# A change to a kernel

A Trainium2 kernel in raw Bass. Each change is traced through the code before it is run; then its result is given, and at the end why.

## The inputs

From the reference program:

~~~python
D_MODEL = 1024
BATCH = 1
SEQ = 256
DEPTH = 2
HEAD_DIM = 64
N_HEADS_A = D_MODEL // (2 * HEAD_DIM)
N_HEADS_B = D_MODEL // (2 * HEAD_DIM)
N_HEADS_C = D_MODEL // (2 * HEAD_DIM)
A_WIDTH = N_HEADS_A * HEAD_DIM
B_WIDTH = N_HEADS_B * HEAD_DIM
HYB_IN = 3 * A_WIDTH + 3 * B_WIDTH + N_HEADS_B
DIFF_QK = 2 * N_HEADS_C * HEAD_DIM
DIFF_V = N_HEADS_C * 2 * HEAD_DIM
D_FF = 2816
CONV_WIDTH = 3
ROPE_THETA = 10000.0
DILATED_PATTERNS = ((128, 1), (512, 4), (2048, 16))
BLOCK_Q = 128
NORM_EPS = 1e-6
SUBLN_EPS = 1e-5
N_EVEN = (DEPTH + 1) // 2
N_ODD = DEPTH // 2
CHUNK = 64
Q_BLOCK = 128
EPS = 1e-6
A_HEADS = 8
A_NOPE = 64
A_ROPE = 32
A_VDIM = 64
A_QLORA = 256
A_KVLORA = 128
B_HEADS = 4
B_DIM = 64
POOL_WINDOWS = (2, 4, 8, 16)
POOL_CH = 64
A_WIDTH_2 = A_HEADS * A_VDIM
B_WIDTH_2 = B_HEADS * B_DIM
C_WIDTH = len(POOL_WINDOWS) * POOL_CH
D_MIX = A_WIDTH_2 + B_WIDTH_2 + C_WIDTH
A_IN = A_QLORA + A_KVLORA + A_ROPE
B_IN = 3 * B_WIDTH_2
D_IN = A_IN + B_IN + C_WIDTH
def setup_inputs(seed=0):
    out = dict(first_inputs(seed))
    for name, value in second_inputs(seed + 1).items():
        if name != "x":
            out[name + "_2"] = value
    return out
def setup_inputs(seed=0):
    import zlib
    import numpy as np
    out = dict(_drawn_inputs(seed))
    spreads = {}
    factors = {'q_norm_g_2': 5.3,
     'kv_norm_g_2': 3.049,
     'final_g_2': 21.821,
     'pool_scale_2': 2.824,
     'b_group_2': 15.222}
    for name, (base, spread) in spreads.items():
        noise = np.random.default_rng([zlib.crc32(name.encode()), seed]).standard_normal(out[name].shape)
        drawn = base * np.exp(spread * noise) if base else spread * noise
        out[name] = __import__('jax').numpy.asarray(drawn.astype(out[name].dtype))
    for name, factor in factors.items():
        out[name] = (out[name] * factor).astype(out[name].dtype)
    return out
~~~

## The kernel

This version passes the check below. Parts that the changes do not touch are left out, as marked.

~~~python
import math
import numpy as np
import concourse.bass as bass
from concourse import mybir
from contextlib import ExitStack
F32 = mybir.dt.float32
F32R = mybir.dt.float32r
ALU = mybir.AluOpType
ACT = mybir.ActivationFunctionType
AX = mybir.AxisListType
P = 128
S = 256
NT = S // P
D = 1024
KT = D // P
HD = 64
DFF = 2816
FT = DFF // P
NFB = FT // 2
# ... lines 20 to 26 left out
AHEAD = 2
# ... lines 28 to 31 left out
MLA_QK = 96
MLA_SCALE = float(MLA_QK) ** -0.5
G0W, G1W, G2W = 416, 512, 512
C_FB = 0
C_HYB = 1
C_HYB_OUT = C_HYB + 12
C_FFN = [C_HYB_OUT + 4, 0]
C_DIFF = C_FFN[0] + 3 * NFB
# ... lines 40 to 55 left out
SMALL, SMALL_N = _columns([
# ... lines 57 to 59 left out
CONST, CONST_N = _columns([
# ... lines 61 to 65 left out
MLA_BANKS = (2, 0)
# ... lines 67 to 69 left out
T_L0, T_L0O, T_F0, T_L1, T_L1O, T_F1 = range(6)
def t_layer(l, j):
    return 6 + 4 * l + j
def build(nc, x, stream, small, const, fgain, out):
    es = ExitStack()
    with es:
# ... lines 76 to 88 left out
        qT = sb("qT", [P, 8, S])
        kT = sb("kT", [P, 8, S])
# ... lines 91 to 97 left out
        sm = sb("scores_masked", [P, 2, 384])
        probs = sb("probs", [P, 4, 384])
        pr, prT = probs[:, 0:2, :], probs[:, 2:4, :]
# ... lines 101 to 103 left out
        zm, sw = sb("stick_z", [P, 4, 384]), probs
        mla_tok = (qk_tok[:, :, 0:384], c_tok)
# ... lines 106 to 141 left out
        B = [es.enter_context(nc.psum_tensor(f"bank{i}", [P, 512], F32)) for i in range(8)]
# ... lines 143 to 152 left out
        qk_tok_ready, qk_tr, qkT_ready, v_ready = map(sem, ("qk_tok_ready", "qk_transposed", "qkT_ready", "v_ready"))
        rope_ready = sem("rope_ready")
        f_z, f_neg, f_ln, negc_ready = map(sem, ("forget_z_ready", "forget_neg_ready", "forget_ln_ready", "neg_c_ready"))
        s_done, nm_ready, p_ready, p_tr, pT_ready, pv_done, o_done = map(sem, (
# ... lines 157 to 173 left out
        z_done, na_ready, nexp_ready, ln_ready, sp_ready, cum_done, d_ready, a_ready, spv_done = map(sem, (
# ... lines 175 to 180 left out
        def cs(name, a=0, b=None):
            lo, hi = CONST[name]
            return con[:, lo + a:hi if b is None else lo + b]
        def ps(name, a=0, b=None):
            lo, hi = SMALL[name]
            return sml[:, lo + a:hi if b is None else lo + b]
        ident = cs("ident")
# ... lines 188 to 209 left out
        def _(pool):
# ... lines 211 to 228 left out
            for j in range(8):
# ... lines 230 to 232 left out
                nc.gpsimd.tensor_tensor(hrs[:, cols], msq[:, cols], cs("minus_half", 0, 2), ALU.pow).then_inc(hrs_ready, 1)
            rms()
            rms()
            for l in range(LAYERS):
# ... lines 237 to 240 left out
                nc.gpsimd.tensor_tensor(crs[:, :], msq[:, 4:8], cs("minus_half", 0, 4), ALU.pow).then_inc(c_rstd_ready, 1)
# ... lines 242 to 251 left out
        def _(act):
# ... lines 253 to 258 left out
            def split(c, off=0):
                if isinstance(off, int) and c + RING * off >= NCHUNK:
                    return
                u = c % RING
                act.wait_ge(chunk_in[u], (off + c // RING) * 16 + 16)
                if c >= RING or not isinstance(off, int):
                    act.wait_ge(chunk_used, off * RING + (c - RING + 1))
                n = WIDTH.get(c, CH) // 2
                for half in range(2):
                    cols = slice(half * n, half * n + n)
                    nc.scalar.activation(wh[:, u, cols], raw[:, u, cols], ACT.Copy).then_inc(w_high, 1)
            def rms(additions, by_half=False):
                order = [(t, half) for half in range(2) for t in range(NT)] if by_half else \
                    [(t, half) for t in range(NT) for half in range(2)]
                for i, (t, half) in enumerate(order):
# ... lines 274 to 278 left out
                    ins = nc.scalar.activation(tok[:, t, cols], h[:, t, cols], ACT.Square, scale=float(D) ** -0.5,
# ... lines 280 to 282 left out
            def high(q, dst, gain, free):
                act.wait_ge(chunk_used, free) if free else None
                nk = dst.shape[1]
                for b in range(T_BANKS[q]):
                    act.wait_ge(t_done, T_BASE[q] + b + 1)
                    for k in range(2 * b, min(2 * b + 2, nk)):
                        ins = nc.scalar.activation(dst[:, k, :], B[4 + b][:, (k % 2) * S:(k % 2) * S + S], ACT.Copy,
                                                   scale=gain(k))
                    ins.then_inc(t_high, 1)
            def one(k):
                return cs("ones", 0, 1)
            def qkT_copy(n, dst, tile, rows=P):
                for t in range(NT):
                    act.wait_ge(qk_tr, 2 * n + t + 1)
                    nc.scalar.activation(dst[0:rows, tile:tile + 4, t * P:(t + 1) * P],
                                         B[6 + t][0:rows, :].rearrange("p (a s) -> p a s", a=4), ACT.Copy)\
                        .then_inc(qkT_ready, 1)
            def copy_v(c, banks, at, src=None):
# ... lines 301 to 308 stand in the diff
                    for t, lo, hi in ((0, 0, 128), (1, 128, 384)):
                        ins = nc.scalar.activation(pr[:, a % 2, lo:hi], sm[:, a % 2, lo:hi], ACT.Exp,
                                                   bias=nmax[:, a, t:t + 1], scale=-1.0,
                                                   accum_out=den[:, a, t:t + 1])
                    ins.then_inc(p_ready, 1)
                    if between is not None:
                        between(a)
            def head_squares(a):
                if a % 2 and a >= 3:
                    j = (a - 3) // 2
                    act.wait_ge(o_done, 16 + 2 * j + 2)
                    for t in range(NT):
                        ins = nc.scalar.activation((rope_a, rope_b)[j // 4][:, t, (j % 4) * P:(j % 4 + 1) * P],
# ... lines 322 to 334 stand in the diff
            def plain(c0, n):
                for c in range(c0, c0 + n):
                    split(c + AHEAD)
            def glu(l):
                c0 = C_FFN[l]
                nc_b, nc_w = SMALL["conv_b"][0] + l * FT, SMALL["conv_w"][0] + l * 3 * FT
                def tile(f, fi, u, c, off, lookahead):
# ... lines 342 to 346 left out
                    nc.scalar.activation(conv[:, u, :], B[4 + u][:, 0:S], ACT.Identity, bias=bcol,
                                         scale=wcol).then_inc(conv_init, 1)
                    if lookahead is not None:
# ... lines 350 to 352 left out
                def high_part(fi, u, buf, free):
                    act.wait_ge(hid_ready, fi + 1)
                    if free is not None:
# ... lines 356 to 358 left out
                plain(c0, 1)
                tile(0, f0, 0, c0, 0, c0 + 1 + AHEAD)
# ... lines 361 to 363 left out
                with act.Fori(0, (NFB - 1) // 2) as i:
                    for j in range(2):
                        c = c0 + 2 + 3 * j
                        for u in range(2):
                            fi = i * 4 + (f0 + 2 + 2 * j + u)
                            f = i * 4 + (2 + 2 * j + u)
                            if u == 0:
                                split(c + AHEAD, i * 2)
                            tile(f, fi, u, c + u, i * 2, c + 1 + AHEAD if u == 0 else None)
# ... lines 373 to 375 left out
            def moe(l):
                c0 = C_LAYER[l] + C_MOE
                e0, g0 = l * NE, l * NG
                def gathered(g):
                    for b in range(2):
                        act.wait_ge(gx_done, 2 * (g0 + g) + b + 1)
                        for k in range(4 * b, 4 * b + 4):
                            ins = nc.scalar.activation(xh[:, k, (g % 2) * P:(g % 2 + 1) * P],
                                                       B[2 + b][:, (k % 4) * P:(k % 4 + 1) * P], ACT.Copy,
                                                       scale=ps("norm2_g", l * KT + k, l * KT + k + 1))
# ... lines 386 to 395 left out
                def turn(i, c, off, end=False, extra=None):
                    split(c + AHEAD, off)
                    if extra is not None:
                        extra()
                    high_part(i + e0)
                    split(c + 1 + AHEAD, off)
                    silu(i + (e0 + 1), c + 1, off)
                    if not end:
                        split(c + 2 + AHEAD, off)
# ... lines 405 to 412 left out
                nc.scalar.activation(rw[:, 13, 0:2], rw[:, 12, 0:2], ACT.Exp).then_inc(r_exp2, 1)
# ... lines 414 to 424 left out
                for g in range(NG):
# ... lines 426 to 429 left out
                    turn(EG * g + 2, c + 6, 0, False, None if end else lambda: gathered(g + 1))
                    with act.Fori(3, EG - 1 - end) as i:
                        turn(i + EG * g, c, i)
                    turn(EG * (g + 1) - 1 - end, c + 3 * (EG - 1 - end), 0, end)
# ... lines 434 to 437 left out
                split(c0 + 3 * NE - 2 + AHEAD)
                split(c0 + 3 * NE - 1 + AHEAD)
                result(NG - 1, c0 + 3 * NE - 1)
                with act.If(overflow):
                    turn_is = over_turn[l]
                    act.wait_ge(turn_is, 2)
                    for k in range(KT):
                        nc.scalar.activation(x_over[:, k, :], B[2 + k // 4][:, (k % 4) * P:(k % 4 + 1) * P], ACT.Copy,
                                             scale=ps("norm2_g", l * KT + k, l * KT + k + 1))
# ... lines 447 to 462 left out
            split(AHEAD)
            act.wait_ge(chunk_used, C_FB + 1)
            nc.scalar.activation(f_w[0], B[2][0:8, 0:S], ACT.Identity,
                                 bias=sml[0:8, SMALL["b_f"][0]:SMALL["b_f"][1]]).then_inc(f_z, 1)
            act.wait_ge(f_neg, 1)
# ... lines 468 to 474 stand in the diff
            high(T_F0, xh, lambda k: ps("ffn_g", k, k + 1), C_FFN[0])
            split(C_FFN[0] - 1 + AHEAD)
            glu(0)
            rms(2)
# ... lines 479 to 486 stand in the diff
            rms(3, True)
            high(T_F1, xh, lambda k: ps("ffn_g", KT + k, KT + k + 1), C_FFN[1])
            split(C_FFN[1] - 1 + AHEAD)
            glu(1)
            rms(4)
            for l in range(LAYERS):
# ... lines 493 to 495 left out
                plain(c0, 2)
# ... lines 497 to 502 left out
                plain(c0 + 2, 2)
# ... lines 504 to 506 left out
                plain(c0 + 4, 2)
                copy_v(c0 + 5, 0, 512)
                def stick(function, first, n, ready, done, x, **kw):
                    for i in range(first, first + n):
                        act.wait_ge(ready, 4 * l + i + 1)
                        nc.scalar.activation(x[:, i, :], x[:, i, :], function, **kw).then_inc(done, 1)
                def mla_plain(i, at, with_v):
                    first = MLA_BANKS[i % 2]
                    act.wait_ge(*((mla_group, 2 * l + i // 2 + 1) if i % 2 == 0 else (chunk_used, c0 + C_UQ + i // 2 + 1)))
                    act.wait_ge(qk_tr, 2 * (n + at) + 2)
                    for t in range(NT):
                        src = B[first + t][:, 0:512 if with_v else 384].rearrange("p (a d) -> p a d", a=4)
                        if with_v:
                            nc.scalar.activation(v[:, t, 256 * (i % 2):256 * (i % 2) + 256].rearrange("p (a d) -> p a d", a=4),
                                                 src[:, :, HD:2 * HD], ACT.Copy).then_inc(v_ready, 1)
                        nc.scalar.activation(mla_tok[i % 2][:, t, :].rearrange("p (a d) -> p a d", a=4)[:, :, 0:HD],
                                             src[:, :, 0:HD], ACT.Copy).then_inc(mla_q_copied, 1)
                stick(ACT.Exp, 0, 2, na_ready, nexp_ready, sw)
                mla_plain(0, 0, False)
                mla_plain(1, 0, False)
                stick(ACT.Exp, 2, 2, na_ready, nexp_ready, sw)
                qkT_copy(n + 1, qT, 0, MLA_QK)
                stick(ACT.Ln, 0, 4, nexp_ready, ln_ready, sw, bias=1.0)
                mla_plain(2, 1, True)
# ... lines 531 to 549 stand in the diff
                plain(c0 + C_OUT2, 3)
                rms(6 + 2 * l, True)
                high(t_layer(l, 3), xh, lambda k: ps("norm2_g", l * KT + k, l * KT + k + 1), c0 + C_ROUTER)
                split(c0 + C_ROUTER - 1 + AHEAD)
                plain(c0 + C_ROUTER, 1)
                act.wait_ge(r_sub, l + 1)
                nc.scalar.activation(rw[:, 2, 0:8], rw[:, 1, 0:8], ACT.Exp).then_inc(r_exp, 1)
# ... lines 557 to 559 left out
        def _(dve):
# ... lines 561 to 566 left out
            def split(c, off=0):
                if isinstance(off, int) and c + RING * off >= NCHUNK:
                    return
                u = c % RING
                n = WIDTH.get(c, CH) // 2
                for half in range(2):
                    cols = slice(half * n, half * n + n)
                    dve.wait_ge(w_high, off * (2 * RING) + (2 * c + half + 1))
                    ins = tt(wl[:, u, cols], raw[:, u, cols], wh[:, u, cols].bitcast(F32), ALU.subtract)
                ins.then_inc(w_low, 1)
            def plain(c0, n):
                for c in range(c0, c0 + n):
                    split(c + AHEAD)
# ... lines 580 to 586 left out
            def low(q, dst, hi, gain):
                nk = dst.shape[1]
                for b in range(T_BANKS[q]):
                    dve.wait_ge(t_high, T_BASE[q] + b + 1)
                    for k in range(2 * b, min(2 * b + 2, nk)):
                        ins = stt(dst[:, k, :], B[4 + b][:, (k % 2) * S:(k % 2) * S + S], gain(k),
                                  hi[:, k, :].bitcast(F32), ALU.mult, ALU.subtract)
                    ins.then_inc(t_low, 1)
            def one(k):
                return cs("ones", 0, 1)
            def rope(n, c, banks, cos, sin):
                dve.wait_ge(chunk_used, c + 1)
                for t in range(NT):
                    src = B[banks + t][:, :].rearrange("p (a d) -> p a d", a=8)
                    co = cs(cos, t * HD, (t + 1) * HD).unsqueeze(1).broadcast_to([P, 8, HD])
                    si = cs(sin, t * HD, (t + 1) * HD).unsqueeze(1).broadcast_to([P, 8, HD])
# ... lines 603 to 610 left out
            def scaled(n, c, banks, parts):
                dve.wait_ge(chunk_used, c + 1)
                for t in range(NT):
                    dve.wait_ge(qk_tr, 2 * (n - 1) + t + 1)
# ... lines 615 to 635 stand in the diff
                        link(ts(rden[:, a, :], rden[:, a, :], lamb[:, 6:7], None, ALU.mult))
                    dve.wait_ge(pv_done, first + a + 1)
                    for t in range(NT):
                        z = B[4 + a % 2][:, t * dv:(t + 1) * dv]
                        col = (a // 2 if diff else a) * dv
                        o = tok[:, t, col:col + dv]
                        if diff and a % 2:
                            ins = stt(o, z, rden[:, a, t:t + 1], o, ALU.mult, ALU.add)
                        else:
# ... lines 645 to 661 stand in the diff
                    dve.wait_ge(hrs_ready, j + 1)
                    for t in range(NT):
                        o = tok[:, t, j * P:(j + 1) * P]
# ... lines 665 to 668 left out
            def add_bank(t, half, c):
                if c is None:
# ... lines 671 to 676 left out
            def out_projection(c0):
                split(c0 + AHEAD)
                split(c0 + 1 + AHEAD)
                for half in range(2):
                    add_bank(0, half, None)
                    add_bank(1, half, c0 + 2 * half + 1)
                    if half == 0:
                        split(c0 + 2 + AHEAD)
# ... lines 685 to 781 left out
            def moe(l):
# ... lines 783 to 800 left out
                def turn(e, c, off, weight, end=False, extra=None):
                    split(c + AHEAD, off)
                    if extra is not None:
                        extra()
                    low_part(e)
                    split(c + 1 + AHEAD, off)
                    hidden(e + 1, weight)
                    if not end:
                        split(c + 2 + AHEAD, off)
# ... lines 810 to 868 left out
            split(AHEAD)
            for j in range(2):
                lo = SMALL["lam"][0] + 2 * j * HD
                link(nc.vector.tensor_tensor_reduce(lamw[:, :], sml[:, lo:lo + HD], sml[:, lo + HD:lo + 2 * HD], 1.0, 0.0,
# ... lines 873 to 878 left out
            dve.wait_ge(f_ln, 1)
            dve.wait_ge(f_neg, 1)
            link(tt(f_w[5], f_w[4], f_w[3], ALU.add))
# ... lines 882 to 891 stand in the diff
                if g < 2:
                    rope(n, c, banks, *(("cos_q", "sin_q"), ("cos_k", "sin_k"))[g])
                else:
# ... lines 895 to 902 stand in the diff
            normed(1)
            low(T_F0, xl, xh, lambda k: ps("ffn_g", k, k + 1))
            split(C_FFN[0] - 1 + AHEAD)
            glu(0)
            normed(2)
            low(T_L1, xl, xh, lambda k: ps("attn_g", KT + k, KT + k + 1))
# ... lines 909 to 916 stand in the diff
            normed(3)
            low(T_F1, xl, xh, lambda k: ps("ffn_g", KT + k, KT + k + 1))
            split(C_FFN[1] - 1 + AHEAD)
            glu(1)
            gained(4, 1)
            for l in range(LAYERS):
# ... lines 923 to 926 left out
                plain(c0, 4)
                dve.wait_ge(c_rstd_ready, l + 1)
                for t in range(NT):
# ... lines 930 to 932 left out
                    tt(rope_a[:, t, 0:32], kr, cs("cos_m", 32 * t, 32 * t + 32), ALU.mult)
                    tt(rope_b[:, t, 0:16], kr[:, 16:32], cs("sin_m", 32 * t, 32 * t + 16), ALU.mult)
                    link(tt(rope_b[:, t, 16:32], kr[:, 0:16], cs("sin_m", 32 * t + 16, 32 * t + 32), ALU.mult))
                    tt(kr_tok[:, t, :], rope_a[:, t, 0:32], rope_b[:, t, 0:32], ALU.add).then_inc(c_tok_ready, 1)
                scaled(n, c0 + 3, 2, [(0, 256, HD ** -0.5), (256, 512, 1.0)])
                low(t_layer(l, 1), cl, ch, lambda k: ps("c_g", l * 3 + k, l * 3 + k + 1))
                def stick_masked(first):
                    for i in range(first, first + 2):
                        dve.wait_ge(z_done, 4 * l + i + 1)
                        link(tt(zm[:, i, :], B[4 + i % 2][:, 0:384], cs("strict"), ALU.add))
                        stt(sw[:, i, :], zm[:, i, :], -1.0, zm[:, i, :], ALU.mult, ALU.min).then_inc(na_ready, 1)
                def mla_rotated(i):
                    first = MLA_BANKS[i]
                    for t in range(NT):
                        dve.wait_ge(mla_q_copied, 8 * l + 2 * i + t + 1)
                        src = B[first + t][:, 0:384].rearrange("p (a d) -> p a d", a=4)
                        a = rope_a[:, t, 0:128].rearrange("p (a d) -> p a d", a=4)
                        b = rope_b[:, t, 0:128].rearrange("p (a d) -> p a d", a=4)
                        co = cs("cos_m", 32 * t, 32 * t + 32).unsqueeze(1).broadcast_to([P, 4, 32])
                        si = cs("sin_m", 32 * t, 32 * t + 32).unsqueeze(1).broadcast_to([P, 4, 32])
# ... lines 953 to 955 left out
                        tt(mla_tok[i][:, t, :].rearrange("p (a d) -> p a d", a=4)[:, :, 64:96], a, b, ALU.add)\
                            .then_inc(qk_tok_ready, 1)
                def mla_shared(i):
                    for t in range(NT):
                        dve.wait_ge(mla_q_copied, 8 * l + 4 + 2 * i + t + 1)
                        nc.vector.tensor_copy(mla_tok[i][:, t, :].rearrange("p (a d) -> p a d", a=4)[:, :, 64:96],
                                              kr_tok[:, t, :].unsqueeze(1).broadcast_to([P, 4, 32]))\
                            .then_inc(qk_tok_ready, 1)
                def stick_minus(first):
                    for i in range(first, first + 2):
                        dve.wait_ge(cum_done, 4 * l + i + 1)
                        tt(zm[:, i, :], zm[:, i, :], B[4 + i % 2][:, 0:384], ALU.subtract).then_inc(d_ready, 1)
                split(c0 + 4 + AHEAD)
                split(c0 + 5 + AHEAD)
# ... lines 970 to 973 left out
                for i in range(4):
                    dve.wait_ge(ln_ready, 4 * l + i + 1)
                    stt(sw[:, i, :], zm[:, i, :], 0.0, sw[:, i, :], ALU.max, ALU.add).then_inc(sp_ready, 1)
# ... lines 977 to 980 left out
                def other_outputs(a):
                    if a == 6:
                        dve.wait_ge(pool_y, l + 1)
                        scale = ps("pool_scale", l * 256, l * 256 + 256).unsqueeze(1).broadcast_to([P, NT, 256])
# ... lines 985 to 991 stand in the diff
                split(c0 + C_OUT2 + 1)
                out_projection(c0 + C_OUT2)
                normed(6 + 2 * l)
                low(t_layer(l, 3), xl, xh, lambda k: ps("norm2_g", l * KT + k, l * KT + k + 1))
                split(c0 + C_ROUTER - 1 + AHEAD)
                plain(c0 + C_ROUTER, 1)
# ... lines 998 to 1000 left out
        def _(pe):
# ... lines 1002 to 1006 left out
            def group(c0, n, banks, width, q=None, done=None):
                kt = KT // n
                for j in range(n):
                    u = (c0 + j) % RING
                    pe.wait_ge(w_low, c0 + j + 1)
                    for t in range(NT):
                        for kk in range(kt):
                            k = j * kt + kk
                            if q is not None and t == 0 and k % 2 == 0:
# ... lines 1016 to 1019 left out
                        if done is not None and j == n - 1 and t < NT - 1:
# ... lines 1021 to 1023 left out
            def narrow(c, width, o, q):
                u = c % RING
                pe.wait_ge(w_low, c + 1)
                for k in range(KT):
                    lo = k * width
                    if k % 2 == 0:
                        pe.wait_ge(t_low, T_BASE[q] + k // 2 + 1)
                    ins = product(o[0:width, 0:S], wh[:, u, lo:lo + width], wl[:, u, lo:lo + width], xh[:, k, :], xl[:, k, :],
# ... lines 1032 to 1036 left out
            def normed_transposes(q):
# ... lines 1038 to 1040 left out
                for t in range(NT):
                    for b in range(T_BANKS[q]):
                        if t and b % 2 == 0:
                            pe.wait_ge(tok_ready, n + 2 + b // 2)
                        for k in (2 * b, 2 * b + 1):
                            at = (k % 2) * S + t * P
                            ins = nc.tensor.transpose(B[4 + b][:, at:at + P], tok[:, t, k * P:(k + 1) * P], ident)
                        if t:
                            ins.then_inc(t_done, 1)
            def transposes(q, src, need, nk=KT, sem=None):
                pe.wait_ge(tok_ready if sem is None else sem, need)
                for b in range(T_BANKS[q]):
                    for k in range(2 * b, min(2 * b + 2, nk)):
                        for t in range(NT):
                            at = (k % 2) * S + t * P
                            ins = nc.tensor.transpose(B[4 + b][:, at:at + P], src[:, t, k * P:(k + 1) * P], ident)
# ... lines 1057 to 1059 left out
            def qk_transposes(n, width=P, src=qk_tok):
                for t in range(NT):
                    pe.wait_ge(qk_tok_ready, 2 * n + t + 1)
                    if n:
                        pe.wait_ge(qkT_ready, 2 * (n - 1) + t + 1)
                    for j in range(4):
# ... lines 1066 to 1072 stand in the diff
                    if g in (2, 3):
                        pe.wait_ge(qk_tok_ready, 2 * (n0 + g - 2) + 2)
                    if g in (4, 5):
                        pe.wait_ge(qk_tok_ready, 2 * (n0 + g - 2) + 2)
                    b = 2 * (g % 2)
# ... lines 1078 to 1088 stand in the diff
                        ins = mm(o[:, lo:hi], q[:, t * P:(t + 1) * P], k[:, 0:hi - lo], start=True, stop=f is None)
                        if f is not None:
                            ins = mm(o[:, lo:hi], f, f_w[4][:, 0:hi - lo], start=False, stop=True)
                    ins.then_inc(s_done, 1)
                def turn(a):
                    pe.wait_ge(p_ready, first + a + 1)
# ... lines 1095 to 1101 stand in the diff
                    if a >= 2:
                        pe.wait_ge(o_done, first + a - 1)
                    z = B[4 + a % 2]
                    pt = prT[:, a % 2, :]
# ... lines 1106 to 1124 stand in the diff
                              bank_done))
            def clear():
                for i in range(4):
                    mm(B[i][:, :], zero[:, 0:P], zero[:, :], start=True, stop=False, skip_group_check=True)
            def down(c, off, buf, last):
                u = c % RING
                pe.wait_ge(w_low, off * RING + (c + 1))
                for t in range(NT):
                    for half in range(2):
                        for k in range(2):
                            lo = k * D + half * 512
                            ins = product(B[2 * half + t][:, :], gh[:, buf, k, t * P:(t + 1) * P],
                                          gl[:, buf, k, t * P:(t + 1) * P], wh[:, u, lo:lo + 512], wl[:, u, lo:lo + 512],
# ... lines 1138 to 1141 left out
            def glu(l):
                c0 = C_FFN[l]
                f0 = l * FT
                def up(fi, u, c, off, q=None):
                    if u is not None and (not isinstance(off, int) or c >= c0 + 2):
# ... lines 1147 to 1149 left out
                    for g in range(2):
                        for k in range(KT):
                            lo = k * 2 * P + g * P
                            if q is not None and g == 0 and k % 2 == 0:
                                pe.wait_ge(t_low, T_BASE[q] + k // 2 + 1)
                            ins = product(B[4 + u][:, g * S:(g + 1) * S], wh[:, s, lo:lo + P], wl[:, s, lo:lo + P],
# ... lines 1156 to 1169 left out
            def moe(l):
# ... lines 1171 to 1217 left out
                def down_sums(e, c, off, last):
# ... lines 1219 to 1221 left out
                    for half in range(2):
                        for k in range(2):
                            lo = k * D + half * 512
# ... lines 1225 to 1229 left out
                def turn(e, c, off, g, last=False, first=None):
                    up(e + 1, c, off, g, lambda: turn_hid(e))
                    if first is not None:
                        if first:
                            pe.wait_ge(ys_ready, 2 * (g0 + first))
                        clear_sums()
                    down_sums(e, c + 2, off, last)
# ... lines 1237 to 1243 left out
                mm(o[:, 136:140], cs("ones"), hot[1], start=False, stop=True).then_inc(place_done, 1)
# ... lines 1245 to 1279 left out
                with pe.If(overflow):
# ... lines 1281 to 1287 left out
                    for t in range(NT):
                        nc.tensor.transpose(B[6][:, t * P:(t + 1) * P], pick[:, t, 0, :], ident)
# ... lines 1290 to 1293 left out
                    with pe.Fori(0, EG) as e:
# ... lines 1295 to 1302 left out
                        for k in range(2):
                            ins = nc.tensor.transpose(B[6][:, k * P:(k + 1) * P], hid[:, 0, k * P:(k + 1) * P], ident)
# ... lines 1305 to 1307 left out
                        for half in range(2):
                            for k in range(2):
                                lo = k * D + half * 512
                                ins = mm(B[half][:, :], hid_over[:, k * P:(k + 1) * P], chunk_over[:, lo:lo + 512],
# ... lines 1312 to 1321 left out
            toks = [0]
            def tokens_ready():
                toks[0] += 2
# ... lines 1325 to 1349 stand in the diff
            glu(1)
            for l in range(LAYERS):
                c0 = C_LAYER[l]
                n = 8 + 5 * l
                vr = 8 + 6 * l
# ... lines 1355 to 1358 left out
                for j in group(c0 + 4, 2, [B[0][:, :], B[1][:, :]], G2W):
                    if j == 0:
                        transposes(t_layer(l, 1), c_tok, 2 * l + 2, 3, c_tok_ready)
                        qk_transposes(n)
                ready(t_layer(l, 1))
                def stick_scores(first):
                    for i in range(first, first + 2):
# ... lines 1366 to 1368 left out
                        r = (i % 2) * HD
                        q, k = sT[r:r + HD, i // 2, :], sT[r:r + HD, 2 + i // 2, :]
                        mm(b[:, 0:S], k[:, 0:P], q, start=True, stop=True)
                        mm(b[:, S:384], k[:, P:S], q[:, P:S], start=True, stop=True).then_inc(z_done, 1)
                def stick_sums(first):
                    for i in range(first, first + 2):
                        pe.wait_ge(sp_ready, 4 * l + i + 1)
                        if i >= 2:
                            pe.wait_ge(d_ready, 4 * l + i - 1)
                        o = B[4 + i % 2]
                        mm(o[:, 0:S], cs("upper"), sw[:, i, 0:S], start=True, stop=False, skip_group_check=True)
                        mm(o[:, P:S], cs("ones"), sw[:, i, S:384], start=False, stop=True, skip_group_check=True)
                        mm(o[:, S:384], cs("upper"), sw[:, i, S:384], start=True, stop=True, skip_group_check=True)\
                            .then_inc(cum_done, 1)
                def latent_q(g):
                    u = (c0 + C_UQ) % RING
                    for t in range(NT):
                        for k in range(2):
                            lo = k * 768 + g * 384
                            ins = product(B[MLA_BANKS[g] + t][:, 0:384], ch[:, k, t * P:(t + 1) * P],
                                          cl[:, k, t * P:(t + 1) * P], wh[:, u, lo:lo + 384], wl[:, u, lo:lo + 384],
                                          k == 0, k == 1)
                    ins.then_inc(chunk_used if g else mla_group, 1)
                def latent_kv(g):
                    u = (c0 + C_UKV) % RING
                    pe.wait_ge(qk_tok_ready, 2 * (n + 1 + g) + 2)
                    for t in range(NT):
                        lo = g * 512
                        ins = product(B[MLA_BANKS[g] + t][:, :], ch[:, 2, t * P:(t + 1) * P], cl[:, 2, t * P:(t + 1) * P],
                                      wh[:, u, lo:lo + 512], wl[:, u, lo:lo + 512], True, True)
# ... lines 1399 to 1402 left out
                pe.wait_ge(qkT_ready, 2 * n + 2)
                stick_scores(0)
                pe.wait_ge(v_ready, vr + 2)
                latent_q(1)
                stick_scores(2)
                qk_transposes(n + 1, MLA_QK, mla_tok[0])
                pe.wait_ge(w_low, c0 + C_UKV + 1)
                latent_kv(0)
                qk_transposes(n + 2, MLA_QK, mla_tok[1])
                latent_kv(1)
# ... lines 1413 to 1423 stand in the diff
                            mm(o, v[:, 0, col:col + HD], cs("pool", g * 384, g * 384 + S), start=True, stop=False,
                               skip_group_check=True)
                            ins = mm(o[:, P:S], v[:, 1, col:col + HD], cs("pool", g * 384 + S, (g + 1) * 384),
                                     start=False, stop=True, skip_group_check=True)
                        ins.then_inc(pool_d, 1)
                    if a == 3:
                        pe.wait_ge(pool_dT, l + 1)
                        for t in range(NT):
                            for g in range(4):
                                lo = SMALL["pool_w"][0] + (l * 4 + g) * HD
                                at = t * S + g * HD
                                ins = mm(B[6][:, at:at + HD], dT[:, g, t * P:(t + 1) * P], sml[0:HD, lo:lo + HD],
                                         start=True, stop=True)
                        ins.then_inc(pool_y, 1)
                        for i in range(4):
                            pe.wait_ge(a_ready, 4 * l + i + 1)
                            lo, col = i * HD, 512 + i * HD
                            z0, z1 = (B[7][:, t * S + lo:t * S + lo + HD] for t in range(NT))
                            mm(z0, zm[:, i, 0:P], v[:, 0, col:col + HD], start=True, stop=True)
# ... lines 1443 to 1450 stand in the diff
                n = NG + NE
                narrow(c0 + C_ROUTER, n, B[0], t_layer(l, 3))
                pe.wait_ge(r_biased, l + 1)
                for t in range(NT):
                    ins = nc.tensor.transpose(B[0][:, S + t * n:S + (t + 1) * n], rT[:, t * P:(t + 1) * P], ident[0:n, 0:n])
# ... lines 1456 to 1465 left out
def _constants():
    f = np.float32
    con = np.zeros((P, CONST_N), f)
    def put(name, a):
        lo, hi = CONST[name]
        con[0:a.shape[0], lo:hi] = a.reshape(a.shape[0], hi - lo)
    i = np.arange(P)
    put("ident", np.eye(P, dtype=f))
# ... lines 1474 to 1480 left out
    put("dilated", packed(np.where(count > 0, np.log(np.maximum(count, 1)), NEG).astype(f)))
    put("causal", packed(np.where(lag >= 0, 0.0, NEG).astype(f)))
    put("chunked", packed(np.where(s // 64 <= t // 64, 0.0, NEG).astype(f)))
# ... lines 1484 to 1523 left out
        for lo, hi in groups:
# ... lines 1525 to 1546 left out
        c0 = C_LAYER[l]
# ... lines 1548 to 1560 left out
def _small(a):
    small = np.zeros((P, SMALL_N), np.float32)
    def put(name, part):
        lo, hi = SMALL[name]
# ... lines 1565 to 1598 left out
~~~

## The check

Each version is built for the chip and then run in the instruction-level simulator with its race detector on. The run must end, and the outputs must be finite and agree with the reference within bounds. A version can fail by a data race, a semaphore race, a deadlock, NaN or inf, wrong values, a read of memory that it has not written, or a refusal by the build. The simulator fills memory that was never written with NaN and refuses most reads of bytes that still belong to an earlier tile.

## Change 1, to the kernel above

~~~diff
--- before.py
+++ after.py
@@ -301,8 +301,8 @@
                 act.wait_ge(chunk_used, c + 1)
                 for t in range(NT):
                     nc.scalar.activation(v[:, t, at:at + 512], B[banks + t][:, :], ACT.Copy).then_inc(v_ready, 1)
-            def softmaxes(first, n, between=None):
-                for a in range(n):
+            def softmaxes(first, heads, between=None):
+                for a in heads:
                     act.wait_ge(nm_ready, first + a + 1)
                     if a >= 2:
                         act.wait_ge(p_tr, first + a - 1)
@@ -322,13 +322,15 @@
                                                    tok[:, t, j * P:(j + 1) * P], ACT.Square,
                                                    accum_out=hss[:, 2 * j + t:2 * j + t + 1])
                     ins.then_inc(hss_ready, 1)
-            def projections(c0, qk_first, attention):
+            def projections(c0, qk_first, first):
                 for g in range(6):
                     c = c0 + 2 * g
                     split(c + AHEAD)
                     if 1 <= g <= 4:
                         n = qk_first + g - 1
                         qkT_copy(n, (qT, kT)[(g - 1) % 2], 4 * ((g - 1) // 2))
+                    if g == 5:
+                        softmaxes(first, (0, 1))
                     split(c + 1 + AHEAD)
                     if g >= 4:
                         copy_v(c + 1, 2 * (g % 2), 512 * (g - 4))
@@ -468,7 +470,7 @@
             link(nc.scalar.activation(f_w[2], f_w[1], ACT.Exp))
             nc.scalar.activation(f_w[3], f_w[2], ACT.Ln, bias=1.0).then_inc(f_ln, 1)
             projections(C_HYB, 0, 0)
-            softmaxes(0, 16)
+            softmaxes(0, range(2, 16))
             high(T_L0O, xh, one, C_HYB_OUT)
             plain(C_HYB_OUT, 3)
             rms(1, True)
@@ -479,8 +481,8 @@
             high(T_L1, xh, lambda k: ps("attn_g", KT + k, KT + k + 1), C_DIFF)
             act.wait_ge(lam_sum, 1)
             nc.scalar.activation(lamb[:, 2:4], lamb[:, 0:2], ACT.Exp).then_inc(lam_exp, 1)
-            projections(C_DIFF, 4, 0)
-            softmaxes(16, 16, head_squares)
+            projections(C_DIFF, 4, 16)
+            softmaxes(16, range(2, 16), head_squares)
             head_squares(17)
             high(T_L1O, xh, lambda k: gain_sub[:, 0:1], C_DIFF_OUT)
             plain(C_DIFF_OUT, 3)
@@ -531,19 +533,17 @@
                 qkT_copy(n + 2, qT, 4, MLA_QK)
                 mla_plain(3, 2, True)
                 qkT_copy(n + 3, kT, 0, MLA_QK)
+                softmaxes(32 + 8 * l, (0, 1))
                 qkT_copy(n + 4, kT, 4, MLA_QK)
+                stick(ACT.Exp, 0, 4, d_ready, a_ready, zm)
                 def other_mixers(a):
-                    if a == 0:
-                        stick(ACT.Exp, 0, 2, d_ready, a_ready, zm)
-                    if a == 1:
-                        stick(ACT.Exp, 2, 2, d_ready, a_ready, zm)
                     if a == 2:
                         act.wait_ge(pool_d, l + 1)
                         for j in range(2):
                             ins = nc.scalar.activation(dT[:, 2 * j:2 * j + 2, :],
                                                        B[6 + j][0:HD, :].rearrange("p (g s) -> p g s", g=2), ACT.Copy)
                         ins.then_inc(pool_dT, 1)
-                softmaxes(32 + 8 * l, 8, other_mixers)
+                softmaxes(32 + 8 * l, range(2, 8), other_mixers)
                 split(c0 + C_OUT2)
                 split(c0 + C_OUT2 + 1)
                 high(t_layer(l, 2), xh, one, c0 + C_OUT2)
@@ -615,21 +615,21 @@
                     for a, b, f in parts:
                         ins = ts(qk_tok[:, t, a:b], B[banks + t][:, a:b], f, None, ALU.mult)
                     ins.then_inc(qk_tok_ready, 1)
-            def attention(first, n, masks, scale, dv, diff, between=None):
+            def attention(first, n, masks, scale, dv, diff, between=None, score_bank=0, turned_bank=6):
                 def scores(a):
                     dve.wait_ge(s_done, first + a + 1)
                     if a >= 2:
                         dve.wait_ge(p_ready, first + a - 1)
                     for t, lo, hi in ((0, 0, 128), (1, 128, 384)):
                         ins = nc.vector.tensor_tensor_reduce(
-                            sm[:, a % 2, lo:hi], B[a % 2][:, lo:hi], cs(masks(a), lo, hi), -scale, 3e38,
+                            sm[:, a % 2, lo:hi], B[score_bank + a % 2][:, lo:hi], cs(masks(a), lo, hi), -scale, 3e38,
                             ALU.add, ALU.min, nmax[:, a, t:t + 1])
                     ins.then_inc(nm_ready, 1)
                 def probs(a):
                     dve.wait_ge(p_tr, first + a + 1)
                     if a >= 2:
                         dve.wait_ge(pv_done, first + a - 1)
-                    nc.vector.tensor_copy(prT[:, a % 2, :], B[2 + a % 2][:, 0:384]).then_inc(pT_ready, 1)
+                    nc.vector.tensor_copy(prT[:, a % 2, :], B[turned_bank + a % 2][:, 0:384]).then_inc(pT_ready, 1)
                 def outputs(a):
                     link(nc.vector.reciprocal(rden[:, a, :], den[:, a, :]))
                     if diff and a % 2:
@@ -645,17 +645,20 @@
                             ins = ts(o, z, rden[:, a, t:t + 1], None, ALU.mult)
                     ins.then_inc(o_done, 1)
                     dve.wait_ge(o_done, first + a + 1)
-                scores(0)
-                scores(1)
-                probs(0)
-                for a in range(n):
-                    if a + 2 < n:
-                        scores(a + 2)
-                    if a + 1 < n:
-                        probs(a + 1)
-                    outputs(a)
-                    if between is not None:
-                        between(a)
+                def start():
+                    scores(0)
+                    scores(1)
+                def rest():
+                    probs(0)
+                    for a in range(n):
+                        if a + 2 < n:
+                            scores(a + 2)
+                        if a + 1 < n:
+                            probs(a + 1)
+                        outputs(a)
+                        if between is not None:
+                            between(a)
+                return start, rest
             def head_norms(a):
                 if a % 2 and a >= 3:
                     j = (a - 3) // 2
@@ -882,10 +885,13 @@
             link(nc.vector.memset(f_w[2], 1.0))
             nc.vector.tensor_tensor_scan(f_w[4], f_w[2], f_w[5], 0.0, ALU.mult, ALU.add)\
                 .then_inc(negc_ready, 1)
-            def projections(c0, qk_first, kinds):
+            def projections(c0, qk_first, kinds, start):
                 for g in range(6):
                     c = c0 + 2 * g
-                    plain(c, 2)
+                    split(c + AHEAD)
+                    if g == 5:
+                        start()
+                    split(c + 1 + AHEAD)
                     if g < 4:
                         kinds(g, qk_first + g, c + 1, 2 * (g % 2))
             def kinds0(g, n, c, banks):
@@ -895,8 +901,9 @@
                     scaled(n, c, banks, [(0, 512, HD ** -0.5 if g == 2 else 1.0)])
             def kinds1(g, n, c, banks):
                 rope(n, c, banks, *(("cos_q", "sin_q"), ("cos_k", "sin_k"))[g % 2])
-            projections(C_HYB, 0, kinds0)
-            attention(0, 16, lambda a: "dilated" if a < 8 else "causal", 1.0, HD, False)
+            start, rest = attention(0, 16, lambda a: "dilated" if a < 8 else "causal", 1.0, HD, False)
+            projections(C_HYB, 0, kinds0, start)
+            rest()
             nc.vector.engine_nop().then_inc(tok_ready, 2)
             low(T_L0O, xl, xh, one)
             out_projection(C_HYB_OUT)
@@ -909,8 +916,9 @@
             dve.wait_ge(lam_exp, 1)
             link(tt(lamb[:, 5:6], lamb[:, 3:4], lamb[:, 2:3], ALU.subtract))
             link(ts(lamb[:, 6:7], lamb[:, 5:6], -LAM_INIT, None, ALU.add))
-            projections(C_DIFF, 4, kinds1)
-            attention(16, 16, lambda a: "causal", 1.0, P, True, head_norms)
+            start, rest = attention(16, 16, lambda a: "causal", 1.0, P, True, head_norms)
+            projections(C_DIFF, 4, kinds1, start)
+            rest()
             head_norms(17)
             low(T_L1O, xl, xh, lambda k: gain_sub[:, 0:1])
             out_projection(C_DIFF_OUT)
@@ -985,7 +993,9 @@
                         tt(tok[:, :, 768:1024], B[6][:, :].rearrange("p (t d) -> p t d", t=NT), scale, ALU.mult)
                         dve.wait_ge(spv_done, l + 1)
                         nc.vector.tensor_copy(tok[:, :, 512:768], B[7][:, :].rearrange("p (t d) -> p t d", t=NT))
-                attention(32 + 8 * l, 8, lambda a: "chunked", MLA_SCALE, HD, False, other_outputs)
+                start, rest = attention(32 + 8 * l, 8, lambda a: "chunked", MLA_SCALE, HD, False, other_outputs, 2, 0)
+                start()
+                rest()
                 nc.vector.engine_nop().then_inc(tok_ready, 2)
                 split(c0 + C_OUT2)
                 low(t_layer(l, 2), xl, xh, one)
@@ -1066,7 +1076,7 @@
                         ins = nc.tensor.transpose(B[6 + t][0:width, j * P:(j + 1) * P],
                                                   src[:, t, j * width:(j + 1) * width], ident)
                     ins.then_inc(qk_tr, 1)
-            def projections(c0, n0, q):
+            def projections(c0, n0, q, start):
                 for g in range(6):
                     if g == 1:
                         pe.wait_ge(f_z, 1)
@@ -1078,11 +1088,15 @@
                     for j in group(c0 + 2 * g, 2, [B[b][:, :], B[b + 1][:, :]], 512, q if g == 0 else None):
                         if j == 0 and 1 <= g <= 4:
                             qk_transposes(n0 + g - 1)
-            def attention(first, n, operands, v_of, dv, forget=None, between=None):
+                        if j == 0 and g == 5:
+                            pe.wait_ge(qkT_ready, 2 * (n0 + 4))
+                            pe.wait_ge(v_ready, n0 + 2)
+                            start()
+            def attention(first, n, operands, v_of, dv, forget=None, between=None, score_bank=0, turned_bank=6):
                 def scores(a):
                     if a >= 2:
                         pe.wait_ge(nm_ready, first + a - 1)
-                    o = B[a % 2]
+                    o = B[score_bank + a % 2]
                     q, k = operands(a)
                     f = forget(a) if forget else None
                     for lo, hi, t in ((0, 128, 0), (128, 384, 1)):
@@ -1095,7 +1109,7 @@
                     if a >= 2:
                         pe.wait_ge(pT_ready, first + a - 1)
                     for j in range(3):
-                        ins = nc.tensor.transpose(B[2 + a % 2][:, j * P:(j + 1) * P], pr[:, a % 2, j * P:(j + 1) * P], ident)
+                        ins = nc.tensor.transpose(B[turned_bank + a % 2][:, j * P:(j + 1) * P], pr[:, a % 2, j * P:(j + 1) * P], ident)
                     ins.then_inc(p_tr, 1)
                 def values(a):
                     pe.wait_ge(pT_ready, first + a + 1)
@@ -1106,19 +1120,20 @@
                     mm(z[:, 0:dv], pt[:, 0:P], v_of(a, 0), start=True, stop=True)
                     mm(z[:, dv:2 * dv], pt[:, P:2 * P], v_of(a, 0), start=True, stop=False)
                     mm(z[:, dv:2 * dv], pt[:, 2 * P:3 * P], v_of(a, 1), start=False, stop=True).then_inc(pv_done, 1)
-                scores(0)
-                scores(1)
-                if between is not None:
-                    between(-1)
-                turn(0)
-                for a in range(n):
-                    if a + 2 < n:
-                        scores(a + 2)
-                    if between is not None:
-                        between(a)
-                    if a + 1 < n:
-                        turn(a + 1)
-                    values(a)
+                def start():
+                    scores(0)
+                    scores(1)
+                def rest():
+                    turn(0)
+                    for a in range(n):
+                        if a + 2 < n:
+                            scores(a + 2)
+                        if between is not None:
+                            between(a)
+                        if a + 1 < n:
+                            turn(a + 1)
+                        values(a)
+                return start, rest
             def out_projection(c0, q):
                 for half in range(2):
                     run(group(c0 + 2 * half, 2, [B[2 * half][:, :], B[2 * half + 1][:, :]], 512, None if half else q,
@@ -1325,25 +1340,28 @@
                 return toks[0]
             normed_transposes(T_L0)
             narrow(C_FB, 8, B[2], T_L0)
-            projections(C_HYB, 0, None)
             def head_rows(a):
                 r = (a % 2) * HD
                 return qT[r:r + HD, a // 2, :], kT[r:r + HD, a // 2, :]
-            pe.wait_ge(qkT_ready, 8)
-            pe.wait_ge(negc_ready, 1)
+            def hybrid_heads(a):
+                if a == 8:
+                    pe.wait_ge(negc_ready, 1)
+                return head_rows(a)
+            start, rest = attention(0, 16, hybrid_heads, lambda a, t: v[:, t, a * HD:(a + 1) * HD], HD,
+                                    lambda a: ident[0:8, a - 8:a - 7].broadcast_to([8, P]) if a >= 8 else None)
+            projections(C_HYB, 0, None, start)
             pe.wait_ge(v_ready, 4)
-            attention(0, 16, head_rows, lambda a, t: v[:, t, a * HD:(a + 1) * HD], HD,
-                      lambda a: ident[0:8, a - 8:a - 7].broadcast_to([8, P]) if a >= 8 else None)
+            rest()
             pe.wait_ge(const_in, 16)
             transposes(T_L0O, tok, tokens_ready())
             out_projection(C_HYB_OUT, T_L0O)
             normed_transposes(T_F0)
             glu(0)
             normed_transposes(T_L1)
-            projections(C_DIFF, 4, T_L1)
-            pe.wait_ge(qkT_ready, 16)
+            start, rest = attention(16, 16, head_rows, lambda a, t: v[:, t, (a // 2) * P:(a // 2 + 1) * P], P)
+            projections(C_DIFF, 4, T_L1, start)
             pe.wait_ge(v_ready, 8)
-            attention(16, 16, head_rows, lambda a, t: v[:, t, (a // 2) * P:(a // 2 + 1) * P], P)
+            rest()
             transposes(T_L1O, tok, tokens_ready())
             out_projection(C_DIFF_OUT, T_L1O)
             normed_transposes(T_F1)
@@ -1413,11 +1431,9 @@
                 stick_sums(0)
                 qk_transposes(n + 3, MLA_QK, mla_tok[0])
                 stick_sums(2)
-                qk_transposes(n + 4, MLA_QK, mla_tok[1])
-                pe.wait_ge(qkT_ready, 2 * (n + 5))
-                pe.wait_ge(v_ready, vr + 6)
                 def other_mixers(a):
-                    if a == -1:
+                    if a == 0:
+                        pe.wait_ge(qkT_ready, 2 * (n + 5))
                         for g in range(4):
                             o = B[6 + g // 2][0:HD, (g % 2) * S:(g % 2 + 1) * S]
                             col = 768 + g * HD
@@ -1443,8 +1459,16 @@
                             mm(z1, zm[:, i, P:S], v[:, 0, col:col + HD], start=True, stop=False)
                             ins = mm(z1, zm[:, i, S:384], v[:, 1, col:col + HD], start=False, stop=True)
                         ins.then_inc(spv_done, 1)
-                attention(32 + 8 * l, 8, lambda a: (qT[0:MLA_QK, a, :], kT[0:MLA_QK, a, :]),
-                          lambda a, t: v[:, t, a * HD:(a + 1) * HD], HD, None, other_mixers)
+                def latent_heads(a):
+                    if a in (0, 4):
+                        pe.wait_ge(qkT_ready, 2 * (n + (4 if a == 0 else 5)))
+                    return qT[0:MLA_QK, a, :], kT[0:MLA_QK, a, :]
+                start, rest = attention(32 + 8 * l, 8, latent_heads, lambda a, t: v[:, t, a * HD:(a + 1) * HD], HD, None,
+                                        other_mixers, 2, 0)
+                start()
+                qk_transposes(n + 4, MLA_QK, mla_tok[1])
+                pe.wait_ge(v_ready, vr + 6)
+                rest()
                 transposes(t_layer(l, 2), tok, tokens_ready())
                 out_projection(c0 + C_OUT2, t_layer(l, 2))
                 normed_transposes(t_layer(l, 3))
~~~

### Trace

**1. Hunks, in order.**
- ACT `softmaxes` takes an iterable of heads.
- ACT `projections` gets `first` and runs heads 0 and 1 at g == 5, touching `sm`, `pr`, `den`, `nm_ready`, `p_ready`.
- The ACT calls become `range(2, 16)`, with `first` 0 and 16.
- ACT latent layers: heads 0 and 1 go between `qkT_copy(n + 3)` and `qkT_copy(n + 4)`. The four `zm` exponentials now stand together behind `qkT_copy(n + 4)`, ahead of head 2.
- DVE `attention` returns `start, rest`. Its score bank is 0 or 2, its turned bank 6 or 0. DVE `projections` calls `start()` between its two splits of g == 5.
- PE `projections` calls `start()` after two waits at g == 5, j == 0. PE `attention` has the same banks and split.
- PE main: `negc_ready` moves into `hybrid_heads(8)`, and `qkT_ready` moves into `projections`.
- PE latent layers: pool work moves from `between(-1)` to `a == 0`, with a `qkT_ready` wait. `latent_heads` waits at a = 0 and 4, and `start()` precedes `qk_transposes(n + 4)`.

**2. Are B[0] and B[1] free at the early scores?** With `b = 2 * (g % 2)`, g = 4 fills banks 0 and 1, and g = 5 fills 2 and 3. The readers of g = 4 are the two ACT copies of `copy_v(c + 1, 0, 0)`, each incrementing `v_ready`. C_HYB: n0 = 0, the wait is 2, and the counter goes 1, 2 at g = 4 and 3, 4 at g = 5. C_DIFF: n0 = 4, the wait is 6, and the counter starts at 4 and reaches 6 after g = 4. Both values match, so `pe.wait_ge(v_ready, n0 + 2)` frees both banks. The open sums of g = 5 lie in banks 2 and 3. The PSUM page makes `first_mm` clear only its own bank, so the scores leave those sums alone.

**3. Are qT and kT complete?** `qkT_copy` runs for n0 to n0+3 with two increments each, so the last value is 2·(n0+4): 8, then 16. The wait asks exactly that. All 16 heads' operands are then present, and no later copy writes them during this attention.

**4. Can g == 5 deadlock?** Take C_HYB, c0 = 1.
- ACT at g = 4: split(11), qkT_copy(3), split(12), copy_v(10). At g = 5: split(13), softmax 0 and 1, split(14), copy_v(12).
- DVE at g = 4: split(11), split(12). At g = 5: split(13), scores 0 and 1, split(14).
- PE at g = 5: chunk 11, start, chunk 12.

PE needs `w_low` for chunks 11 and 12, both produced at g = 4, before any new wait. ACT's split(13) waits `chunk_used >= 13 - RING + 1`. RING's line is left out, but for RING of 3 or more this is a chunk of group 4 or earlier. Then PE's `s_done` feeds DVE, `nm_ready` feeds ACT, and only `rest()` waits `p_ready`. PE waits `v_ready` 4 after chunk 12, and ACT's copy_v(12) depends on chunk 12 and softmaxes that are already fed. No cycle.

**5. Turned banks 6 and 7 in the first two attentions.** Their last contents come from `qk_transposes`, read by ACT `qkT_copy`; the wait of step 3 covers those reads. Inside `rest`, turn(0) writes B[6], turn(1) B[7], and turn(2) writes B[6] after `pT_ready >= first + 1`, which is DVE's copy of head 0. Turn(15) waits `first + 14`, the copy of head 13 from the same bank. `values` uses banks 4 and 5 only. Afterwards `transposes(T_L0O)` reuses banks 4 to 7; values(15) has waited `pT_ready` first + 16, and `tok_ready` follows the last outputs. Closed.

**6. The moved negc wait.** `f_w[4]` is read only where `forget` is not None, at a >= 8. `operands(a)` is called before the `mm`, so the wait is issued at a = 8 ahead of the first read. DVE raises `negc_ready` before its projections.

**7. Shared SBUF at the early heads.** DVE writes `sm[:, 0]`, `sm[:, 1]` and `nmax`; ACT writes `pr` and `den`. At first = 16 the earlier users finished before the output projection and `t_done`, which ACT's `high` waited on. The masks' load is waited somewhere in left-out DVE lines; nothing printed between the old projections and the old attention waits for it, and `rope` reads `con` at g = 0 already. Heads at a >= 2 keep their `p_tr` wait, and `head_squares` does nothing at 0 and 1, so no callback was lost.

**8. Latent layers: banks 2 and 3 for scores.** `latent_kv(0)` fills B[2], B[3]; ACT `mla_plain(2, 1, True)` reads them for v and for the nope part. `start()` no longer has `v_ready >= vr + 6` in front, so are the v reads over? latent_heads(0) waits `qkT_ready >= 2·(n+4)`, whose last increment is in `qkT_copy(n + 3)`, behind mla_plain(2) and mla_plain(3) on ACT. The PSUM page calls the ScalarE queue strict FIFO, and the increment fires on that later instruction's completion. That covers B[2], B[3], and B[0], B[1] for the turned data. DVE's `mla_rotated` reads were closed by the `qk_tok_ready` wait in `latent_kv`.

**9. Latent operands.** qT tiles 0–3 come from n+1, 4–7 from n+2, kT 0–3 from n+3, kT 4–7 from n+4. Heads 0–3 need 2·(n+4); head 4 waits 2·(n+5). Scores 0 and 1 read kT tiles 0 and 1, and `qkT_copy(n + 4)` writes tiles 4–7: disjoint. `n` is rebound by `n = NG + NE` only after `rest()` has returned.

**10. `sw` is `probs`.** ACT's early heads write slots 0 and 1, which `stick_sums(0)` reads. Softmax 0 waits `nm_ready`, which follows `s_done`, issued on PE after `stick_sums(2)`; matmuls complete in program order, so all four slots are read by then. prT in slots 2 and 3 is written later still.

**11. Latent waiting order.** PE: stick_sums(2), start, qk_transposes(n+4), v wait, rest. ACT: qkT_copy(n+3), softmax 0 and 1, qkT_copy(n+4), four exponentials, heads 2 to 7. DVE's calls of `stick_minus` and `mla_shared` are in left-out lines, apparently ahead of `start()`. They need `cum_done` and `mla_q_copied`, whose producers precede the scores on PE and the softmaxes on ACT. `d_ready` therefore comes without the attention, and the exponentials cannot block. qk_transposes(n+4) needs `qkT_ready` 2·(n+3)+2, already met. No loop.

**12. Pool work at a == 0.** It writes B[6], B[7], last used by qk_transposes(n+4). The new wait `2 * (n + 5)` is that copy's final increment, and ACT reaches it without needing turn(0). ACT's `other_mixers(2)` waits `pool_d` after head 2, which needs only `p_tr` of head 0 and PE's scores(2), both issued before the pool block. At a == 3, `pool_dT` frees both banks, and `a_ready` 4l+4 was given before head 2. Turned data now sits in banks 0 and 1, so DVE's copies never meet pool or stick results.

**13. Bank reuse after the latent attention.** Scores(2) rewrites B[2] after `nm_ready` first + 1, the read of head 0; turn(2) rewrites B[0] after `pT_ready` first + 1. `out_projection` takes banks 0 to 3 after `tok_ready`, raised behind all DVE reads.

**14. Weighing.** No fault is found. The riskiest new access is scores(0) into B[2] ahead of the `vr + 6` wait, closed by `pe.wait_ge(qkT_ready, 2 * (n + (4 if a == 0 else 5)))` and ACT's order. Remaining doubt lies in the left-out RING value and DVE calls. The forecast is a pass.

Verdict before the run: it passes the check (chance of passing: 85 in 100).

### Result

The version passed the check.

## Why change 1 passed

A near version failed with a data race:

~~~text
PsumBankConflict: PSUM bank conflict (core 0): Activation READ(bank6) and the earlier PE WRITE(bank6) both use PSUM bank 6, partitions 0-31, and nothing orders them: the earlier instruction is PE instruction #4142 and engine Activation is only synchronized with PE instructions through #4134.
Prior Instruction I-9204 :  PE Matmult out=[dt.float32@bank6_set+384:[[512, 64], [1, 128]]] in=[dt.float32@const_sb_set+3216:[[4412, 128], [1, 128]], dt.float32@v_set+1856:[[2048, 128], [1, 64]]] start_tensor_calc=False stop_tensor_calc=True tile_size=(128, 64) tile_position=(0, 0) 
[cut]
~~~

From that version to this one:

~~~diff
--- before.py
+++ after.py
@@ -1125,6 +1125,4 @@
                     scores(1)
                 def rest():
-                    if between is not None:
-                        between(-1)
                     turn(0)
                     for a in range(n):
@@ -1435,5 +1433,6 @@
                 stick_sums(2)
                 def other_mixers(a):
-                    if a == -1:
+                    if a == 0:
+                        pe.wait_ge(qkT_ready, 2 * (n + 5))
                         for g in range(4):
                             o = B[6 + g // 2][0:HD, (g % 2) * S:(g % 2 + 1) * S]
~~~

It holds because the pool work now begins with `pe.wait_ge(qkT_ready, 2 * (n + 5))`. Its matmuls write B[6] and B[7], which `qk_transposes(n + 4)` filled just before `rest()`. ScalarE empties those banks in `qkT_copy(n + 4, kT, 4, MLA_QK)`, whose second increment brings `qkT_ready` to 2·(n+5). That value therefore means both reads are over.

The near version ran the same block through `between(-1)` at the head of `rest()`, under `if a == -1:`, without that wait. PE had by then waited only for 2·(n+4) and `vr + 6`, both given before those reads. The message's write fits this block: `bank6_set+384` is the second half of g = 1, and `v_set+1856` is 1024 + 832, that is `v[:, 1, 832:]`. It names only "Activation READ(bank6)"; that this is the t = 0 read of `qkT_copy(n + 4)` is likely. #4134 to #4142 fits four t = 1 transposes and four pool matmuls.

The deciding rule is in the message and the PSUM page: two engines may not use one bank and quadrant unordered. The kernel before the change had the wait ahead of `between(-1)`. The move to `a == 0` puts turn(0) and scores(2) first; no run shows the near version with the wait and without the move.

The trace in hindsight. The forecast was right. Step 12 decided it: it names the last users of B[6] and B[7] and closes them with `2 * (n + 5)`, which the near version lacked. Step 14 instead ranks scores(0) into B[2] as the riskiest access; step 8 had closed that.



Step 4 rested on the unprinted RING value, step 7 on an unprinted wait for the masks, and step 11 on where the left-out DVE calls stand ("apparently ahead of `start()`"). The passing run settles these for the simulator; it settles nothing about the chip.

To carry over. When a change moves an attention's start ahead of a transpose into shared PSUM banks, check that every later writer of those banks waits for the count raised by the engine that reads the transpose out. A wait for the preceding copy's count does not cover that read.
